# Convolution on the tensor engine: per-chunk semaphores for the u scratch DMAs, and a later schedule for the shifted loads and the conv matmuls

A Trainium2 kernel in raw Bass, reviewed for correctness before it was run.

## The reference

~~~python
import math
import jax, jax.numpy as jnp
from jax import lax
import numpy as np
D_MODEL = 1024
BATCH = 1
SEQ = 256
DEPTH = 2
ATTN_HEADS = 8
HEAD_DIM = 64
ATTN_WIDTH = ATTN_HEADS * HEAD_DIM
CONV_GROUPS = 8
CONV_WIDTH = D_MODEL - ATTN_WIDTH
CONV_KERNEL = 31
MIX_IN = 3 * ATTN_WIDTH + 2 * CONV_WIDTH
ROPE_THETA = 10000.0
MOBA_BLOCK = 256
MOBA_TOPK = 3
MOBA_Q_CHUNK = 32
PEER_HEADS = 8
PEER_NKEYS = 128
PEER_EXPERTS = PEER_NKEYS * PEER_NKEYS
PEER_QDIM = 256
PEER_HALF = PEER_QDIM // 2
PEER_TOPK = 16
PEER_TOK_CHUNK = 128
DEEPNORM_ALPHA = (2 * DEPTH) ** 0.25
DEEPNORM_BETA = (8 * DEPTH) ** -0.25
LN_EPS = 1e-5
kernel_name = "hymba_moba_conformer_peer_deepnorm"
def layer_norm(x, g, b):
    xf = x.astype(jnp.float32)
    mu = jnp.mean(xf, axis=-1, keepdims=True)
    xc = xf - mu
    var = jnp.mean(xc * xc, axis=-1, keepdims=True)
    y = xc * lax.rsqrt(var + LN_EPS) * g.astype(jnp.float32) + b.astype(jnp.float32)
    return y.astype(x.dtype)
def rope_tables(S):
    pos = jnp.arange(S, dtype=jnp.float32)
    inv = jnp.power(ROPE_THETA, -jnp.arange(0, HEAD_DIM, 2, dtype=jnp.float32) / HEAD_DIM)
    ang = pos[:, None] * inv[None, :]
    return jnp.cos(ang), jnp.sin(ang)
def apply_rope(t, cos, sin):
    tf = t.astype(jnp.float32)
    half = HEAD_DIM // 2
    t1, t2 = tf[..., :half], tf[..., half:]
    out = jnp.concatenate([t1 * cos - t2 * sin, t2 * cos + t1 * sin], axis=-1)
    return out.astype(t.dtype)
def split_heads(t, B, S):
    return t.reshape(B, S, ATTN_HEADS, HEAD_DIM).transpose(0, 2, 1, 3)
def moba_attention(q, k, v):
    B, H, S, Dh = q.shape
    nb = -(-S // MOBA_BLOCK)
    sp = nb * MOBA_BLOCK
    pad = ((0, 0), (0, 0), (0, sp - S), (0, 0))
    kb = jnp.pad(k, pad).reshape(B, H, nb, MOBA_BLOCK, Dh)
    vb = jnp.pad(v, pad).reshape(B, H, nb, MOBA_BLOCK, Dh)
    k_mean = jnp.mean(kb.astype(jnp.float32), axis=3)
    gate = jnp.einsum('bhsd,bhnd->bhsn', q.astype(jnp.float32), k_mean)
    q_blk = jnp.arange(S) // MOBA_BLOCK
    fully_past = jnp.arange(nb)[None, :] < q_blk[:, None]
    gate = jnp.where(fully_past, gate, -jnp.inf)
    n_sel = max(1, min(MOBA_TOPK, nb - 1))
    sel_score, sel_idx = lax.top_k(gate, n_sel)
    sel_valid = jnp.isfinite(sel_score)
    nc = S // MOBA_Q_CHUNK
    scale = HEAD_DIM ** -0.5
    b_ix = jnp.arange(B)[:, None, None, None]
    h_ix = jnp.arange(H)[None, :, None, None]
    def to_chunks(a):
        a = a.reshape(B, H, nc, MOBA_Q_CHUNK, *a.shape[3:])
        return jnp.moveaxis(a, 2, 0)
    def chunk_fn(args):
        q_c, idx_c, valid_c, start = args
        k_sel = kb[b_ix, h_ix, idx_c]
        v_sel = vb[b_ix, h_ix, idx_c]
        own = start // MOBA_BLOCK
        k_own = lax.dynamic_index_in_dim(kb, own, axis=2, keepdims=False)
        v_own = lax.dynamic_index_in_dim(vb, own, axis=2, keepdims=False)
        s_sel = jnp.einsum('bhqd,bhqrpd->bhqrp', q_c, k_sel,
                           preferred_element_type=jnp.float32) * scale
        s_sel = jnp.where(valid_c[..., None], s_sel, -jnp.inf)
        s_sel = s_sel.reshape(B, H, MOBA_Q_CHUNK, n_sel * MOBA_BLOCK)
        q_pos = start + jnp.arange(MOBA_Q_CHUNK)
        k_pos = own * MOBA_BLOCK + jnp.arange(MOBA_BLOCK)
        s_own = jnp.einsum('bhqd,bhpd->bhqp', q_c, k_own,
                           preferred_element_type=jnp.float32) * scale
        s_own = jnp.where(k_pos[None, :] <= q_pos[:, None], s_own, -jnp.inf)
        p = jax.nn.softmax(jnp.concatenate([s_sel, s_own], axis=-1), axis=-1).astype(v.dtype)
        p_sel = p[..., :n_sel * MOBA_BLOCK].reshape(B, H, MOBA_Q_CHUNK, n_sel, MOBA_BLOCK)
        p_own = p[..., n_sel * MOBA_BLOCK:]
        return (jnp.einsum('bhqrp,bhqrpd->bhqd', p_sel, v_sel)
                + jnp.einsum('bhqp,bhpd->bhqd', p_own, v_own))
    starts = jnp.arange(nc, dtype=jnp.int32) * MOBA_Q_CHUNK
    out = lax.map(chunk_fn, (to_chunks(q), to_chunks(sel_idx), to_chunks(sel_valid), starts))
    return jnp.moveaxis(out, 0, 2).reshape(B, H, S, Dh)
def conformer_conv(a, gate, w, b, g, beta):
    u = a * jax.nn.sigmoid(gate)
    u = lax.conv_general_dilated(u, w[:, None, :], window_strides=(1,),
                                 padding=[(CONV_KERNEL - 1, 0)],
                                 dimension_numbers=('NWC', 'WIO', 'NWC'),
                                 feature_group_count=CONV_WIDTH) + b
    return jax.nn.silu(layer_norm(u, g, beta))
def peer_ffn(x, w_q, sub_keys, u_tab, v_tab):
    B, S, D = x.shape
    q = (x @ w_q).reshape(B, S, PEER_HEADS, 2, PEER_HALF)
    s = jnp.einsum('bshcd,hckd->bshck', q, sub_keys, preferred_element_type=jnp.float32)
    top_s, top_i = lax.top_k(s, PEER_TOPK)
    comb = top_s[..., 0, :, None] + top_s[..., 1, None, :]
    comb = comb.reshape(B, S, PEER_HEADS, PEER_TOPK * PEER_TOPK)
    best_s, best_c = lax.top_k(comb, PEER_TOPK)
    i1 = jnp.take_along_axis(top_i[..., 0, :], best_c // PEER_TOPK, axis=-1)
    i2 = jnp.take_along_axis(top_i[..., 1, :], best_c % PEER_TOPK, axis=-1)
    expert = (i1 * PEER_NKEYS + i2).reshape(B, S, PEER_HEADS * PEER_TOPK)
    gates = jax.nn.softmax(best_s, axis=-1).reshape(B, S, PEER_HEADS * PEER_TOPK).astype(x.dtype)
    nc = S // PEER_TOK_CHUNK
    def to_chunks(a):
        a = a.reshape(B, nc, PEER_TOK_CHUNK, *a.shape[2:])
        return jnp.moveaxis(a, 1, 0)
    def chunk_fn(args):
        x_c, e_c, g_c = args
        u = u_tab[e_c]
        h = jax.nn.gelu(jnp.einsum('bcd,bced->bce', x_c, u), approximate=False)
        return jnp.einsum('bce,bced->bcd', g_c * h, v_tab[e_c])
    y = lax.map(chunk_fn, (to_chunks(x), to_chunks(expert), to_chunks(gates)))
    return jnp.moveaxis(y, 0, 1).reshape(B, S, D)
def setup_inputs(seed: int = 0) -> dict:
    key = jax.random.key(seed)
    ks = jax.random.split(key, 16)
    f32 = jnp.float32
    x = jax.random.normal(ks[0], (BATCH, SEQ, D_MODEL), f32)
    col_scale = jnp.concatenate([
        jnp.ones((2 * ATTN_WIDTH,), f32),
        jnp.full((ATTN_WIDTH,), DEEPNORM_BETA, f32),
        jnp.ones((2 * CONV_WIDTH,), f32)])
    w_in = jax.random.normal(ks[1], (DEPTH, D_MODEL, MIX_IN), f32) * D_MODEL ** -0.5 * col_scale
    conv_w = jax.random.normal(ks[2], (DEPTH, CONV_KERNEL, CONV_WIDTH), f32) * CONV_KERNEL ** -0.5
    conv_b = 0.01 * jax.random.normal(ks[3], (DEPTH, CONV_WIDTH), f32)
    conv_ln_g = 1.0 + 0.01 * jax.random.normal(ks[4], (DEPTH, CONV_WIDTH), f32)
    conv_ln_b = 0.01 * jax.random.normal(ks[5], (DEPTH, CONV_WIDTH), f32)
    w_out = jax.random.normal(ks[6], (DEPTH, D_MODEL, D_MODEL), f32) * D_MODEL ** -0.5 * DEEPNORM_BETA
    ln1_g = 1.0 + 0.01 * jax.random.normal(ks[7], (DEPTH, D_MODEL), f32)
    ln1_b = 0.01 * jax.random.normal(ks[8], (DEPTH, D_MODEL), f32)
    peer_wq = jax.random.normal(ks[9], (DEPTH, D_MODEL, PEER_HEADS * PEER_QDIM), f32) * D_MODEL ** -0.5
    peer_keys = jax.random.normal(ks[10], (DEPTH, PEER_HEADS, 2, PEER_NKEYS, PEER_HALF), f32) * PEER_HALF ** -0.5
    peer_u = jax.random.normal(ks[11], (DEPTH, PEER_EXPERTS, D_MODEL), f32) * D_MODEL ** -0.5
    peer_v = jax.random.normal(ks[12], (DEPTH, PEER_EXPERTS, D_MODEL), f32) * DEEPNORM_BETA
    ln2_g = 1.0 + 0.01 * jax.random.normal(ks[13], (DEPTH, D_MODEL), f32)
    ln2_b = 0.01 * jax.random.normal(ks[14], (DEPTH, D_MODEL), f32)
    return {"x": x, "w_in": w_in, "conv_w": conv_w, "conv_b": conv_b,
            "conv_ln_g": conv_ln_g, "conv_ln_b": conv_ln_b, "w_out": w_out,
            "ln1_g": ln1_g, "ln1_b": ln1_b, "peer_wq": peer_wq, "peer_keys": peer_keys,
            "peer_u": peer_u, "peer_v": peer_v, "ln2_g": ln2_g, "ln2_b": ln2_b}
def reference(x, w_in, conv_w, conv_b, conv_ln_g, conv_ln_b, w_out, ln1_g, ln1_b,
              peer_wq, peer_keys, peer_u, peer_v, ln2_g, ln2_b):
    B, S, _ = x.shape
    cos, sin = rope_tables(S)
    cuts = [ATTN_WIDTH, 2 * ATTN_WIDTH, 3 * ATTN_WIDTH, 3 * ATTN_WIDTH + CONV_WIDTH]
    for l in range(DEPTH):
        proj = x @ w_in[l]
        q, k, v, a, g = jnp.split(proj, cuts, axis=-1)
        q = apply_rope(split_heads(q, B, S), cos, sin)
        k = apply_rope(split_heads(k, B, S), cos, sin)
        attn = moba_attention(q, k, split_heads(v, B, S))
        attn = attn.transpose(0, 2, 1, 3).reshape(B, S, ATTN_WIDTH)
        conv = conformer_conv(a, g, conv_w[l], conv_b[l], conv_ln_g[l], conv_ln_b[l])
        mixed = jnp.concatenate([attn, conv], axis=-1) @ w_out[l]
        x = layer_norm(DEEPNORM_ALPHA * x + mixed, ln1_g[l], ln1_b[l])
        ffn = peer_ffn(x, peer_wq[l], peer_keys[l], peer_u[l], peer_v[l])
        x = layer_norm(DEEPNORM_ALPHA * x + ffn, ln2_g[l], ln2_b[l])
    return x
_drawn_inputs = setup_inputs
def setup_inputs(seed=0):
    import zlib
    import numpy as np
    out = dict(_drawn_inputs(seed))
    spreads = {}
    factors = {'conv_b': 2.841, 'conv_ln_g': 3.419, 'conv_ln_b': 3.476}
    for name, (base, spread) in spreads.items():
        noise = np.random.default_rng([zlib.crc32(name.encode()), seed]).standard_normal(out[name].shape)
        drawn = base * np.exp(spread * noise) if base else spread * noise
        out[name] = __import__('jax').numpy.asarray(drawn.astype(out[name].dtype))
    for name, factor in factors.items():
        out[name] = (out[name] * factor).astype(out[name].dtype)
    return out
~~~

## The kernel before

This version passed the check below.

Parts that the change does not touch are left out, as marked.

~~~python
from contextlib import ExitStack
import numpy as np
import concourse.bass as bass
from concourse import mybir
P = 128
SEQ, D, DEPTH = 256, 1024, 2
HEADS, DH = 8, 64
AW = HEADS * DH
CW = D - AW
TAPS = 31
PH, NK, TOPK = 8, 128, 16
HC = 2 * PH
ALPHA = (2 * DEPTH) ** 0.25
EPS = 1e-5
SCALE = DH ** -0.5
MASKED = -1e30
LOWEST = -3e38
TT = SEQ // P
KC = D // P
CT = CW // P
PAIRS = HEADS // 2
HALF = D // 2
# ... lines 23 to 28 left out
TILES = V0 + NK
RING = 4
HI_LEAD, LO_LEAD = 3, 2
WHI_LEAD, WLO_LEAD = 2, 1
GROUP = 8
GROUPS = SEQ // GROUP
GROUP_TILES = NK // 2 // GROUPS
TURN_GROUPS = RING // GROUP_TILES
SHIFTS, SHIFTED = 4, 3
STRIP = P // SHIFTS
WINDOW = 288
TAP_STEPS = (2, 8, 8)
assert SHIFTS * TAP_STEPS[-1] == TAPS + 1
PE_SHARE = SHIFTS * TAP_STEPS[0]
REACH = [SHIFTS * (steps - 1) + SEQ for steps in TAP_STEPS]
assert max(REACH) + SHIFTS - 1 <= WINDOW
PER_CHUNK = TAPS + 3
DVE_TAPS = ((0, 0, 4, 3, 4, 4, 4, 3), (4, 6, 4, 6, 2, 0, 6, 4))
assert sum(map(sum, DVE_TAPS)) == 2 * TAPS - PE_SHARE
PROBS_RING = 4
TURNS = NK // RING
LAST = TURNS - 1
TOP_GROUPS = 4
AT_START, AT_NORM = (20, 4), (0, 44)
KEEP_X = 5
SCORE_GROUPS = HC // TOP_GROUPS
PAIR_HEADS = 2
WIDE_TURN, EXP_TURN, CHOSEN_TURN = 7, 8, 14
ADD_LAG, GELU_LAG = RING, RING - 1
G_TURN = TURNS // 2
A_RESTS = ((1, 0, 1, 0),) * 6 + ((1, 1, 1, 0),) * 2
B_RESTS = (0, 1, 1, 0)
C_RESTS = (1, 1, 1)
PARTS = 3
SEG = NK // 2
WIDE, NARROW = 4, 4
WIDE_SUMS = WIDE * TOPK
SUMS = WIDE_SUMS + (TOPK - WIDE) * NARROW
assert (WIDE + 1) * (NARROW + 1) > TOPK
DVE_STEPS = 465
class Signal:
    def __init__(self, ctx, nc, name, per_layer, unit=1, primed=0):
        self.sem = ctx.enter_context(nc.semaphore(name))
# ... lines 72 to 93 left out
def build(nc, x_in, stream, keys_t, conv_p, ln_p, rope, causal, x1_dram, out):
    f32, f32r, u32, bf16 = (mybir.dt.float32, mybir.dt.float32r, mybir.dt.uint32,
                            mybir.dt.bfloat16)
    ALU, ACT = mybir.AluOpType, mybir.ActivationFunctionType
    X = mybir.AxisListType.X
    ds = bass.ds
    ctx = ExitStack()
    with ctx:
# ... lines 102 to 151 left out
        k_t = inside("k_t", 63488, [P, PAIRS, SEQ])
        four_taps = inside("four_taps_of_strips", 68608, [P, SHIFTS, SHIFTED * PER_CHUNK - SHIFTS])
        tri_f = inside("causal_f", 67584, [P, P])
        pr = inside("probs", 73728, [P, PROBS_RING, 3 * P])
        p_t = inside("probs_t", 79872, [P, PROBS_RING, 3 * P])
        shifted = [inside(f"shifted_u{n}", at, [P, SHIFTS, WINDOW])
                   for n, at in enumerate((73728, 86016, 90624))]
        spread = [inside(f"spread_taps{n}", at, [P, SHIFTS, TAP_STEPS[n], STRIP])
                  for n, at in enumerate((79872, 95232, 99328))]
        mixed = inside("mixed", 104448, [P, KC, 2, SEQ], f32r)
# ... lines 162 to 171 left out
        top_i = inside("top_index", t0 + 11264, [P, TT, HC, TOPK])
        best_v = inside("best_values", t0 + 13312, [P, TT, PH, TOPK])
        best_c = inside("best_places", t0 + 14336, [P, TT, PH, TOPK], u32)
        gate = inside("gates", t0 + 15360, [P, TT, PH, TOPK])
        comb = inside("pair_sums", t0, [P, PAIR_HEADS * TT, SUMS])
        comb_rest = inside("pair_sums_rest", t0 + 4096, [P, PAIR_HEADS * TT, SUMS])
        cmp = inside("place_matches", t0, [P, 2, TT, TOPK, TOPK])
        hit = inside("matched_keys", t0 + 4096, [P, 2, TT, TOPK, TOPK])
        def late(name, n, dt=f32):
            return inside(name, s_at + 1024 * n, [P, TT, PH, TOPK], dt)
        e1, e2, row_u, col_u = late("first_keys", 0), late("second_keys", 1), late("row_place", 2, u32), late("column_place", 3, u32)
        row_f, col_f, narrow_u, narrow_f = late("row_place_f", 4), late("column_place_f", 5), late("narrow_place", 6, u32), late("narrow_place_f", 7)
        is_narrow, place_f = late("is_narrow", 8), late("place_f", 9)
        gate_sum = inside("gate_sums", s_at + 10752, [P, TT, PH])
        gate_inv = inside("gate_inverses", s_at + 10816, [P, TT, PH])
        cut = [0]
        def piece(n):
            cut[0] += n
            assert cut[0] <= 160
            return small[:, cut[0] - n:cut[0]]
        row_max, neg_max, row_sum, row_inv = piece(16), piece(16), piece(16), piece(16)
        ln_sum, ln_mean, ln_squares = piece(2 * TT), piece(TT), piece(TT)
        ln_std, ln_rstd, eps = piece(TT), piece(TT), piece(1)
        strip_sum, strip_part = piece(STRIP), piece(STRIP)
        bank = [ctx.enter_context(nc.psum_tensor(f"bank{n}", [P, 512], f32)) for n in range(8)]
        acc_banks = bank[0:4]
        ring_banks = bank[4:8]
        ag_banks = [bank[2 * c:2 * c + 2] for c in range(CT)]
        conv_banks = {1: bank[5], 2: bank[7], 3: bank[6]}
        mean_bank, var_bank, pt_bank, pv_bank = bank[0], bank[1], bank[4], bank[5]
        score_banks = bank[6:8]
        def signal(name, per_layer, unit=1, primed=0):
            return Signal(ctx, nc, name, per_layer, unit, primed)
        raw_in = [signal(f"raw_in{j}", TILES // RING, 16) for j in range(RING)]
        hi_done = signal("hi_done", TILES)
        lo_done = [signal(f"lo_done{j}", TILES // RING) for j in range(RING)]
        tile_used = signal("tile_used", TILES, primed=RING)
        x_loaded = [signal(f"x_loaded{t}", 1, 16) for t in range(TT)]
        consts_made = signal("consts_made", 1)
        pool_setup = signal("pool_setup", 1)
        x_ready = signal("x_ready", 2 * TT, primed=2 * TT)
        xt_used = signal("first_chunks_used", 1)
        first_summed = signal("first_tokens_summed", 2)
        half_summed = signal("second_tokens_half_summed", 2)
        rope_in, ln1_in = signal("rope_in", 1, 16), signal("ln1_params_in", 2, 16)
        conv_in = signal("conv_params_in", 1, 16)
        keys_in = signal("keys_in", 1, 16)
        ln2_in = signal("ln2_params_in", 2, 16)
        xt_ps, xt_hi, xt_lo = signal("xt_ps", 8), signal("xt_hi", 8), signal("xt_lo", 8)
        sig_done, conv_u = signal("sigmoid_done", CT), signal("conv_u", CT)
        rotated, v_done = signal("rotated", 2 * TT), signal("v_done", TT)
        qk_ps, qk_done = signal("qk_t_ps", 4), signal("qk_t_done", 4)
        sc_ps = signal("scores_ps", HEADS)
        masks_made, eps_made = signal("masks_made", 2), signal("eps_made", 1)
        max_done, exp_done = signal("max_done", HEADS), signal("exp_done", 2 * HEADS)
        pr_done, pt_ps = signal("probs_done", HEADS), signal("probs_t_ps", HEADS)
        pt_done, pv_ps = signal("probs_t_done", HEADS), signal("pv_ps", PAIRS)
        mix_hi, mix_lo = signal("mixed_hi", PAIRS), signal("mixed_lo", PAIRS)
        mix_conv_hi, mix_conv = signal("mixed_conv_hi", CT), signal("mixed_conv", CT)
        acc_done, mean_ps = signal("conv_done", 1), signal("conv_mean_ps", 1)
        centred, sq_done = signal("conv_centred_done", 1), signal("conv_squares_done", 1)
        var_ps, var_done = signal("conv_var_ps", 1), signal("conv_var_done", 1)
        std_done, normed = signal("conv_std_done", 1), signal("conv_normed", CT)
        silu_done = signal("silu_done", CT)
        ln_meaned, ln_squared = signal("ln_mean", 2 * TT), signal("ln_squares", 2 * TT)
        ln_root = signal("ln_root", 2 * TT)
        x1_ready = signal("x1_ready", 2 * TT)
        x1_kept, x1_back = signal("x1_in_dram", TT, 16), signal("x1_back", TT, 16)
        u_kept = signal("u_in_dram", SHIFTED, 16)
        shifted_in = signal("shifted_u_in", SHIFTED * SHIFTS, 16)
        four_taps_in = signal("four_taps_in", SHIFTS, 16)
        strips_summed = signal("strip_sums", SHIFTS - 1)
        spread_made, conv_ps = signal("spread_taps_made", SHIFTED), signal("conv_ps", SHIFTED)
        conv_out = signal("conv_ps_out", 2)
        qp_done, sp_ps = signal("peer_q_done", HC), signal("peer_scores_ps", TT * 4)
        s_done = signal("peer_scores_done", TT * 4)
        best_done, gate_exp = signal("best_done", 1), signal("gate_exp", 1)
        chosen, chosen_ps = signal("chosen", 1), signal("chosen_t_ps", TT)
        tables = signal("chosen_tables", TT)
        n_wide = NK - RING * WIDE_TURN
        u_half, u_added = signal("u_half_kept", n_wide), signal("u_added", n_wide)
        gelu_done = signal("gelu_done", NK, primed=RING)
        hot_done, gated_done = signal("onehots_done", 2 * GROUPS), signal("gated_done", 2 * GROUPS)
        blocks_made = signal("key_blocks_made", 5)
        g_ps, w_done = signal("gate_matrix_ps", 2 * GROUPS), signal("w_done", 2 * GROUPS, primed=2)
        whi_done, wlo_done = signal("w_hi_done", NK), signal("w_lo_done", NK)
        out_done = signal("out_done", 1, 16)
        act_held = ctx.enter_context(nc.semaphore("act_held"))
        pe_held = ctx.enter_context(nc.semaphore("pe_held"))
        dve_held = ctx.enter_context(nc.semaphore("dve_held"))
        pool_held = ctx.enter_context(nc.semaphore("pool_held"))
        dve_steps = ctx.enter_context(nc.semaphore("dve_steps"))
        block = ctx.enter_context(nc.Block())
        @block.sync
        def _(sp):
            def load(turn, rows, j):
                sp.wait_ge(*lo_done[j](0, turn))
                sp.dma_start(raw[:, j, :], stream[ds((RING * rows + j) * P, P), :])\
                  .then_inc(*raw_in[j].one)
            sp.dma_start(raw[:, 0, :], stream[0:P, :]).then_inc(*raw_in[0].one)
            for t in range(TT):
                sp.dma_start(x[:, t, :], x_in[t * P:(t + 1) * P, :]).then_inc(*x_loaded[t].one)
            for j in range(1, RING):
                sp.dma_start(raw[:, j, :], stream[j * P:(j + 1) * P, :]).then_inc(*raw_in[j].one)
            turns = TILES // RING
            attn, conv = WO0 // RING, WO0 // RING + 1
            for layer in range(DEPTH):
                first = layer * turns
                if layer:
                    sp.wait_ge(*tile_used(layer - 1, TILES))
                sp.dma_start(conv_sb[:, :, :], conv_p[ds(layer * P, P), :]).then_inc(*conv_in.one)
                for s in range(SHIFTS):
                    column = (CT - SHIFTED) * PER_CHUNK + s
                    sp.dma_start(four_taps[s * STRIP:(s + 1) * STRIP, :, :],
                                 conv_p[ds(layer * P, P),
                                        column:column + SHIFTED * PER_CHUNK - SHIFTS]
                                 .rearrange("(b c) n -> c b n", c=STRIP))\
                      .then_inc(*four_taps_in.one)
                sp.dma_start(rope_sb[:, :, :, :], rope).then_inc(*rope_in.one)
                with sp.Fori(first + 1, first + attn) as turn:
                    for j in range(RING):
                        load(turn, turn, j)
                for turn, rows in ((attn, conv), (conv, attn)):
                    for j in range(RING):
                        load(first + turn, first + rows, j)
                with sp.Fori(first + conv + 1, first + turns + (layer + 1 < DEPTH)) as turn:
                    for j in range(RING):
                        load(turn, turn, j)
            for t in range(TT):
                for c in range(2):
                    cols = slice(c * HALF, (c + 1) * HALF)
                    sp.wait_ge(*x_ready(DEPTH - 1, 2 * t + c + 1))
                    sp.dma_start(out[t * P:(t + 1) * P, cols], x[:, t, cols])\
                      .then_inc(*out_done.one)
            sp.wait_ge(*out_done(0, 2 * TT))
        @block.gpsimd
        def _(pool):
            nc.gpsimd.iota(iota[:, :], pattern=[[1, P]], base=0, channel_multiplier=0,
# ... lines 310 to 316 left out
            nc.gpsimd.affine_select(out=ident[:, :], in_=ident[:, :], compare_op=ALU.not_equal,
                                    fill=1.0, base=0, pattern=[[-1, P]], channel_multiplier=1)\
              .then_inc(*consts_made.one)
            def diagonal(s):
                return ident[:, s * STRIP:(s + 1) * STRIP]
            pool.wait_ge(*consts_made(0, 1))
            nc.gpsimd.tensor_tensor(strip_sum[:, :], diagonal(0), diagonal(1), ALU.add)\
              .then_inc(*strips_summed.one)
            pool.wait_ge(*strips_summed(0, 1))
            nc.gpsimd.tensor_tensor(strip_part[:, :], strip_sum[:, :], diagonal(2), ALU.add)\
              .then_inc(*strips_summed.one)
            pool.wait_ge(*strips_summed(0, 2))
            nc.gpsimd.tensor_tensor(strip_sum[:, :], strip_part[:, :], diagonal(3), ALU.add)\
              .then_inc(*strips_summed.one)
            for layer in range(DEPTH):
                def w_rest(i, j):
                    pool.wait_ge(*whi_done(layer, RING * i + (j + 1)))
                    nc.gpsimd.tensor_tensor(
                        ws[:, j, 1, :], h[:, ds(i * (RING * SEQ) + j * SEQ, SEQ)],
                        ws[:, j, 0, :].bitcast(f32), ALU.subtract).then_inc(*wlo_done.one)
                with pool.Fori(0, TURNS) as i:
                    for j in range(RING):
                        w_rest(i, j)
        @block.scalar
        def _(act):
            act.wait_ge(*consts_made(0, 1))
            for _ in range(RING):
                act.sem_inc(gelu_done.sem, 1)
            for layer in range(DEPTH):
                def head(turn, j):
                    turn, j = turn + j // RING, j % RING
                    act.wait_ge(*raw_in[j](layer, turn + 1))
                    act.wait_ge(*tile_used(layer, RING * turn + (j - RING + 1)))
                    nc.scalar.activation(hi[:, j, :], raw[:, j, :], ACT.Copy).then_inc(*hi_done.one)
                def x_heads(done):
                    for c in range(4):
                        act.wait_ge(*xt_ps(layer, done + c + 1))
                        nc.scalar.activation(
                            xt[:, 2 * c:2 * c + 2, 0, :],
                            ring_banks[c][:, :].rearrange("p (k t) -> p k t", k=2), ACT.Copy)\
                          .then_inc(*xt_hi.one)
                def root(which, t):
                    act.wait_ge(*ln_meaned(layer, TT * which + t + 1))
                    nc.scalar.activation(ln_spare[:, :], res[:, t, :], ACT.Square,
                                         bias=ln_mean[:, t:t + 1],
                                         accum_out=ln_squares[:, t:t + 1])\
                      .then_inc(*ln_squared.one)
                    act.wait_ge(*ln_squared(layer, TT * which + t + 1))
                    nc.scalar.activation(ln_std[:, t:t + 1], ln_squares[:, t:t + 1], ACT.Sqrt,
                                         scale=1.0 / D, bias=eps[:, :]).then_inc(*ln_root.one)
                if layer == 0:
                    act.wait_ge(*eps_made(0, 1))
                if layer == 0:
                    head(0, AG0)
                x_heads(0)
                for n in range(AG0 + (2 if layer else 1), AG0 + HI_LEAD):
                    head(0, n)
                def qk_transposed(c):
                    act.wait_ge(*qk_ps(layer, c + 1))
                    nc.scalar.activation((q_t, k_t)[c // 2][:, 2 * (c % 2):2 * (c % 2) + 2, :],
                                         acc_banks[c][:, :]
                                         .rearrange("p (k t) -> p k t", k=2),
                                         ACT.Copy).then_inc(*qk_done.one)
                def kept_columns(n, s=0, width=WINDOW):
                    return x1_dram[0:P, n * WINDOW + s:n * WINDOW + s + width]
                def keep_u(n):
                    act.wait_ge(*conv_u(layer, CT - SHIFTED + n + 1))
                    act.dma_start(kept_columns(n), u_pad[:, CT - SHIFTED + n, :])\
                       .then_inc(*u_kept.one)
                def load_shifted(n):
                    act.wait_ge(*u_kept(layer, n + 1))
                    for s in range(SHIFTS):
                        act.dma_start(shifted[n][s * STRIP:(s + 1) * STRIP, :, 0:REACH[n]],
                                      kept_columns(n, s, REACH[n])
                                      .rearrange("(b c) t -> c b t", c=STRIP))\
                           .then_inc(*shifted_in.one)
                for n in range(AG0, QKV0):
                    head(0, n + HI_LEAD)
                    c = (n - AG0) // 2
                    if (n - AG0) % 2:
                        act.wait_ge(*tile_used(layer, n + 1))
                        nc.scalar.activation(sg[:, c, :], ag_banks[c][1][:, 0:SEQ],
                                             ACT.Sigmoid).then_inc(*sig_done.one)
                    if n == AG0 + 4:
                        keep_u(0)
                    if n == AG0 + 5:
                        load_shifted(0)
                    if n == AG0 + 6:
                        keep_u(1)
                load_shifted(1)
                def conv_from_ps(c):
                    act.wait_ge(*conv_ps(layer, c))
                    nc.scalar.activation(acc[:, c, :], conv_banks[c][:, 0:SEQ], ACT.Identity,
                                         scale=1.0, bias=conv_sb[:, c, TAPS:TAPS + 1])\
                      .then_inc(*conv_out.one)
                for m in range(KC):
                    head(0, QKV0 + m + HI_LEAD)
                    if m == 0:
                        keep_u(2)
                    if m == 1:
                        load_shifted(2)
                    if m == 4:
                        conv_from_ps(2)
                    if m == 6:
                        conv_from_ps(3)
                    if m == KC - 1:
                        qk_transposed(0)
                        qk_transposed(1)
                head(0, WO0 - 1)
                act.dma_start(ln1_g[:, :], ln_p[ds(layer * 4, 1), :].to_broadcast([P, D]))\
                   .then_inc(*ln1_in.one)
                act.dma_start(ln1_b[:, :], ln_p[ds(layer * 4 + 1, 1), :].to_broadcast([P, D]))\
                   .then_inc(*ln1_in.one)
                def probs_transposed(g):
                    act.wait_ge(*pt_ps(layer, g + 1))
                    nc.scalar.activation(p_t[:, g % PROBS_RING, :], pt_bank[:, 0:3 * P], ACT.Copy)\
                      .then_inc(*pt_done.one)
                def pv_heads(pair):
                    act.wait_ge(*pv_ps(layer, pair + 1))
                    nc.scalar.activation(mixed[:, pair, 0, :], pv_bank[:, 0:SEQ], ACT.Copy)\
                      .then_inc(*mix_hi.one)
                def exps(g):
                    act.wait_ge(*max_done(layer, g + 1))
                    slot = g % PROBS_RING
                    for t, (c0, c1) in enumerate(((0, P), (P, 3 * P))):
                        nc.scalar.activation(pr[:, slot, c0:c1], score_banks[g % 2][:, c0:c1],
                                             ACT.Exp, scale=SCALE,
                                             bias=neg_max[:, 2 * g + t:2 * g + t + 1],
                                             accum_out=row_sum[:, 2 * g + t:2 * g + t + 1])\
                          .then_inc(*exp_done.one)
                act.wait_ge(*centred(layer, 1))
                nc.scalar.activation(sq[:, :, :], xc[:, :, :], ACT.Square)\
                  .then_inc(*sq_done.one)
                nc.scalar.preload_act_table(ACT.Sqrt)
                head(0, WO0)
                act.wait_ge(*var_done(layer, 1))
                nc.scalar.activation(rstd[:, 0, :], rstd[:, 1, :], ACT.Sqrt)\
                  .then_inc(*std_done.one)
                nc.scalar.preload_act_table(ACT.Silu)
                for c in range(CT):
                    act.wait_ge(*normed(layer, c + 1))
                    nc.scalar.activation(sq[:, c, :], xc[:, c, :], ACT.Silu,
                                         bias=conv_sb[:, c, TAPS + 2:TAPS + 3],
                                         scale=conv_sb[:, c, TAPS + 1:TAPS + 2])\
                      .then_inc(*silu_done.one)
                    act.wait_ge(*silu_done(layer, c + 1))
                    nc.scalar.activation(mixed[:, PAIRS + c, 0, :], sq[:, c, :], ACT.Copy)\
                      .then_inc(*mix_conv_hi.one)
                    if c == 0:
                        qk_transposed(2)
                        qk_transposed(3)
                nc.scalar.preload_act_table(ACT.Exp)
                exps(0)
                act.wait_ge(*tile_used(layer, WO0))
                for t in range(TT):
                    nc.scalar.activation(v_sb[:, t, :], bank[4 + t][:, :], ACT.Copy)\
                      .then_inc(*v_done.one)
                exps(1)
                head(0, WO0 + 1)
                for g in range(HEADS):
                    probs_transposed(g)
                    if g + 2 < HEADS:
                        exps(g + 2)
                    if g < 2:
                        head(0, WO0 + 2 + g)
                    if g >= 2 and g % 2 == 0:
                        pv_heads(g // 2 - 1)
                        head(0, WO0 + PAIRS + g // 2 - 1)
# ... lines 485 to 603 left out
        def _(dve):
# ... lines 605 to 619 left out
            for layer in range(DEPTH):
# ... lines 621 to 716 left out
                def spread_taps():
                    dve.wait_ge(*four_taps_in(layer, SHIFTS))
                    dve.wait_ge(*strips_summed(0, SHIFTS - 1))
                    past = slice(PER_CHUNK + TAPS - SHIFTS + 1, SHIFTED * PER_CHUNK - SHIFTS,
                                 PER_CHUNK)
                    step(vec.memset(four_taps[(SHIFTS - 1) * STRIP:, :, past], 0.0))
                    step.settle()
                    for n, count in enumerate(TAP_STEPS):
                        first = n * PER_CHUNK
                        taps_of = slice(first, first + SHIFTS * (count - 1) + 1, SHIFTS)
                        shape = [P, SHIFTS, count, STRIP]
                        vec.tensor_tensor(
                            spread[n][:, :, :, :],
# ... lines 730 to 1070 left out
        def _(pe):
# ... lines 1072 to 1076 left out
            for layer in range(DEPTH):
# ... lines 1078 to 1108 left out
                                pe.wait_ge(*xt_hi(layer, before + k // 2 + 1))
                            mm(dst, weight(0, n % RING, k), xt[:, k, 0, :], start=k == 0,
                               stop=False)
                    for n, dst in enumerate(dsts, n0):
                        for k in range(KC):
                            if n == n0 and k % 2 == 0:
                                pe.wait_ge(*xt_lo(layer, before + k // 2 + 1))
                            mm(dst, weight(0, n % RING, k), xt[:, k, 1, :], start=False,
                               stop=False)
                        pe.wait_ge(*lo_done[n % RING](layer, n // RING + 1))
                        for k in range(KC):
                            last = mm(dst, weight(1, n % RING, k), xt[:, k, 0, :], start=False,
                                      stop=k == KC - 1)
                        last.then_inc(*tile_used.one)
                def tokens_by_tile(t, slot, stationary, chunks, banks, first, final):
                    for n, (k, col, c) in enumerate(chunks):
                        dst, cols = banks[c][:, :], slice(col, col + HALF)
                        begin = first and n < len(banks)
                        end = final and n >= len(chunks) - len(banks)
                        mm(dst, stationary(0, t, k), hi[:, slot, cols], start=begin, stop=False)
                        mm(dst, stationary(0, t, k), lo[:, slot, cols], start=False, stop=False)
                        last = mm(dst, stationary(1, t, k), hi[:, slot, cols], start=False,
                                  stop=end)
                    return last
                def by_tile(slot, stationary, chunks, banks, first, final):
                    for t in range(TT):
                        last = tokens_by_tile(t, slot, stationary, chunks, banks[t], first, final)
                    last.then_inc(*tile_used.one)
                def last_tiles(wait, stationary):
                    halves = [(0, 0, 0), (0, HALF, 1)]
                    def piece_of(t, j, chunks):
                        return tokens_by_tile(
                            t, j, lambda part, t, k: stationary(part, t, j), chunks,
                            model_banks[t], False, j == RING - 1)
                    for j in range(RING):
                        wait(j)
                        last = piece_of(0, j, halves)
                    last.then_inc(*first_summed.one)
                    for c in range(2):
                        for j in range(RING):
                            last = piece_of(1, j, halves[c:c + 1])
                            if c == 1:
                                last.then_inc(*tile_used.one)
                            elif j == RING - 1:
                                last.then_inc(*half_summed.one)
                def x_part(part, t, k):
                    return xt[:, k, part, t * P:(t + 1) * P]
                def mixed_part(part, t, k):
                    return mixed[:, k, part, t * P:(t + 1) * P]
                model_banks = [[acc_banks[2 * t], acc_banks[2 * t + 1]] for t in range(TT)]
                transpose_x(x_ready, 2 * TT, AT_NORM if layer else AT_START)
                def qk_transposed(c):
                    src = (q_sb, k_sb)[c // 2]
                    pe.wait_ge(*rotated(layer, 2 if c < 2 else 4))
                    for k in range(2):
                        pair = 2 * (c % 2) + k
                        for t in range(TT):
                            last = nc.tensor.transpose(
                                acc_banks[c][:, k * SEQ + t * P:k * SEQ + (t + 1) * P],
                                src[:, t, pair * P:(pair + 1) * P], ident[:, :])
                    last.then_inc(*qk_ps.one)
                early = 2 if layer else 1
                first_by_x(AG0, [ag_banks[0][e][:, 0:SEQ] for e in range(early)], 0)
                for n in range(AG0 + early, QKV0):
                    pe.wait_ge(*lo_done[n % RING](layer, n // RING + 1))
                    tile_by_x(n % RING, ag_banks[(n - AG0) // 2][(n - AG0) % 2][:, 0:SEQ])
                def conv_chunk(n):
                    pe.wait_ge(*spread_made(layer, n + 1))
                    pe.wait_ge(*shifted_in(layer, SHIFTS * (n + 1)))
                    dst = conv_banks[CT - SHIFTED + n]
                    for k in range(TAP_STEPS[n]):
                        for b in range(SHIFTS):
                            last = mm(dst[b * STRIP:(b + 1) * STRIP, 0:SEQ], spread[n][:, b, k, :],
                                      shifted[n][:, b, SHIFTS * k:SHIFTS * k + SEQ],
                                      start=k == 0, stop=k == TAP_STEPS[n] - 1)
                    last.then_inc(*conv_ps.one)
                def qkv_tile(n):
                    g, m = (n - QKV0) // 4, (n - QKV0) % 4
                    pe.wait_ge(*lo_done[n % RING](layer, n // RING + 1))
                    by_tile(n % RING, x_part, [(2 * m, 0, 0), (2 * m + 1, HALF, 0)],
                            [[bank[2 * g]], [bank[2 * g + 1]]], m == 0, m == 3)
                for m in range(KC):
                    if m % 4 == 0:
                        pe.wait_ge(*conv_u(layer, m // 4 + 1))
                    qkv_tile(QKV0 + m)
                    if m == 0:
                        pe.wait_ge(*conv_u(layer, CT))
                    if m in (0, 2, 4):
                        conv_chunk(m // 2)
                    if m == KC - 2:
                        qk_transposed(0)
                        qk_transposed(1)
                def scores(g):
                    if g >= 2:
                        pe.wait_ge(*exp_done(layer, 2 * (g - 1)))
                    dst = score_banks[g % 2]
                    rows = slice(DH * (g % 2), DH * (g % 2) + DH)
                    mm(dst[:, 0:P], ident_b[:, :], tri[:, :], start=True, stop=False)
                    mm(dst[:, 0:P], q_t[rows, g // 2, 0:P], k_t[rows, g // 2, 0:P],
                       start=False, stop=True)
                    mm(dst[:, P:3 * P], q_t[rows, g // 2, P:2 * P], k_t[rows, g // 2, :],
                       start=True, stop=False)
                    mm(dst[:, 2 * P:3 * P], ident_b[:, :], tri[:, :], start=False, stop=True)\
                      .then_inc(*sc_ps.one)
                def probs_transposed(g):
                    pe.wait_ge(*pr_done(layer, g + 1))
                    if g >= 1:
                        pe.wait_ge(*pt_done(layer, g))
                    for c in range(3):
                        last = nc.tensor.transpose(pt_bank[:, c * P:(c + 1) * P],
                                                   pr[:, g % PROBS_RING, c * P:(c + 1) * P],
                                                   ident[:, :])
                    last.then_inc(*pt_ps.one)
                def weighted_values(pair):
                    if pair:
                        pe.wait_ge(*mix_lo(layer, pair))
                    for e in range(2):
                        g = 2 * pair + e
                        pe.wait_ge(*pt_done(layer, g + 1))
                        rows, cols = slice(DH * e, DH * e + DH), slice(g * DH, (g + 1) * DH)
                        mm(pv_bank[rows, 0:SEQ], v_sb[:, 0, cols],
                           p_t[:, g % PROBS_RING, 0:2 * P], start=True, stop=False)
                        last = mm(pv_bank[rows, P:SEQ], v_sb[:, 1, cols],
                                  p_t[:, g % PROBS_RING, 2 * P:3 * P], start=False, stop=True)
                    last.then_inc(*pv_ps.one)
                def conv_project(c, t):
                    n = WO0 + c
                    pe.wait_ge(*mix_conv(layer, c + 1))
                    pe.wait_ge(*lo_done[n % RING](layer, n // RING + 1))
                    last = tokens_by_tile(t, n % RING, mixed_part,
                                          [(PAIRS + c, 0, 0), (PAIRS + c, HALF, 1)],
                                          model_banks[t], c == 0, False)
                    if t == TT - 1:
                        last.then_inc(*tile_used.one)
                pe.wait_ge(*qk_done(layer, 2))
                pe.wait_ge(*conv_out(layer, 2))
                pe.wait_ge(*acc_done(layer, 1))
                for c in range(CT):
                    last = mm(mean_bank[:, 0:SEQ], ones[:, :], acc[:, c, :], start=c == 0,
                              stop=c == CT - 1)
                last.then_inc(*mean_ps.one)
                qkv_tile(WO0 - 4)
                pe.wait_ge(*sq_done(layer, 1))
                for c in range(CT):
                    last = mm(var_bank[:, 0:SEQ], ones[:, :], sq[:, c, :], start=c == 0,
                              stop=c == CT - 1)
                last.then_inc(*var_ps.one)
                qkv_tile(WO0 - 3)
                qk_transposed(2)
                qk_transposed(3)
                qkv_tile(WO0 - 2)
                pe.wait_ge(*qk_done(layer, 4))
                scores(0)
                scores(1)
                qkv_tile(WO0 - 1)
                conv_project(0, 0)
# ... lines 1265 to 1395 left out
def kernel(x, w_in, conv_w, conv_b, conv_ln_g, conv_ln_b, w_out, ln1_g, ln1_b,
# ... lines 1397 to 1400 left out
    L = DEPTH
# ... lines 1402 to 1419 left out
    args = [nc.dram_tensor(f"in_{name}", a.shape, mybir.dt.float32, kind="ExternalInput").ap()
            for name, a in arrays.items()]
    result = nc.dram_tensor("result", (SEQ, D), mybir.dt.float32, kind="ExternalOutput").ap()
    x1_dram = nc.dram_tensor("x1_kept", (SEQ, D), mybir.dt.float32, kind="Internal").ap()
# ... lines 1424 to 1427 left out
~~~

## The change

The three convolution chunks that go through DRAM scratch and the tensor engine each get their own completion semaphore for the store of u and for the four shifted loads. With those in place, the scalar engine can issue the last store before it loads chunk 1. The conv matmuls move one projection tile later, to tiles 1, 3 and 5, so that the tensor engine need not stall on loads still in flight.

~~~diff
--- before.py
+++ after.py
@@ -236,10 +236,10 @@
         ln_meaned, ln_squared = signal("ln_mean", 2 * TT), signal("ln_squares", 2 * TT)
         ln_root = signal("ln_root", 2 * TT)
         x1_ready = signal("x1_ready", 2 * TT)
         x1_kept, x1_back = signal("x1_in_dram", TT, 16), signal("x1_back", TT, 16)
-        u_kept = signal("u_in_dram", SHIFTED, 16)
-        shifted_in = signal("shifted_u_in", SHIFTED * SHIFTS, 16)
+        u_kept = [signal(f"u_in_dram{n}", 1, 16) for n in range(SHIFTED)]
+        shifted_in = [signal(f"shifted_u_in{n}", SHIFTS, 16) for n in range(SHIFTED)]
         four_taps_in = signal("four_taps_in", SHIFTS, 16)
         strips_summed = signal("strip_sums", SHIFTS - 1)
         spread_made, conv_ps = signal("spread_taps_made", SHIFTED), signal("conv_ps", SHIFTED)
         conv_out = signal("conv_ps_out", 2)
@@ -381,16 +381,16 @@
                     return x1_dram[0:P, n * WINDOW + s:n * WINDOW + s + width]
                 def keep_u(n):
                     act.wait_ge(*conv_u(layer, CT - SHIFTED + n + 1))
                     act.dma_start(kept_columns(n), u_pad[:, CT - SHIFTED + n, :])\
-                       .then_inc(*u_kept.one)
+                       .then_inc(*u_kept[n].one)
                 def load_shifted(n):
-                    act.wait_ge(*u_kept(layer, n + 1))
+                    act.wait_ge(*u_kept[n](layer, 1))
                     for s in range(SHIFTS):
                         act.dma_start(shifted[n][s * STRIP:(s + 1) * STRIP, :, 0:REACH[n]],
                                       kept_columns(n, s, REACH[n])
                                       .rearrange("(b c) t -> c b t", c=STRIP))\
-                           .then_inc(*shifted_in.one)
+                           .then_inc(*shifted_in[n].one)
                 for n in range(AG0, QKV0):
                     head(0, n + HI_LEAD)
                     c = (n - AG0) // 2
                     if (n - AG0) % 2:
@@ -402,9 +402,8 @@
                     if n == AG0 + 5:
                         load_shifted(0)
                     if n == AG0 + 6:
                         keep_u(1)
-                load_shifted(1)
                 def conv_from_ps(c):
                     act.wait_ge(*conv_ps(layer, c))
                     nc.scalar.activation(acc[:, c, :], conv_banks[c][:, 0:SEQ], ACT.Identity,
                                          scale=1.0, bias=conv_sb[:, c, TAPS:TAPS + 1])\
@@ -412,9 +411,10 @@
                 for m in range(KC):
                     head(0, QKV0 + m + HI_LEAD)
                     if m == 0:
                         keep_u(2)
-                    if m == 1:
+                        load_shifted(1)
+                    if m == 2:
                         load_shifted(2)
                     if m == 4:
                         conv_from_ps(2)
                     if m == 6:
@@ -1173,9 +1173,9 @@
                     pe.wait_ge(*lo_done[n % RING](layer, n // RING + 1))
                     tile_by_x(n % RING, ag_banks[(n - AG0) // 2][(n - AG0) % 2][:, 0:SEQ])
                 def conv_chunk(n):
                     pe.wait_ge(*spread_made(layer, n + 1))
-                    pe.wait_ge(*shifted_in(layer, SHIFTS * (n + 1)))
+                    pe.wait_ge(*shifted_in[n](layer, SHIFTS))
                     dst = conv_banks[CT - SHIFTED + n]
                     for k in range(TAP_STEPS[n]):
                         for b in range(SHIFTS):
                             last = mm(dst[b * STRIP:(b + 1) * STRIP, 0:SEQ], spread[n][:, b, k, :],
@@ -1190,11 +1190,11 @@
                 for m in range(KC):
                     if m % 4 == 0:
                         pe.wait_ge(*conv_u(layer, m // 4 + 1))
                     qkv_tile(QKV0 + m)
-                    if m == 0:
+                    if m == 1:
                         pe.wait_ge(*conv_u(layer, CT))
-                    if m in (0, 2, 4):
+                    if m in (1, 3, 5):
                         conv_chunk(m // 2)
                     if m == KC - 2:
                         qk_transposed(0)
                         qk_transposed(1)
~~~

## The check

The check is the build for the chip, then a run in the instruction-level simulator with its race detector on. The run must end, and the outputs must be finite and agree with the reference within bounds. The ways it can end:

A. it passes
B. a data race: two accesses to the same memory (SBUF, PSUM or DRAM) that nothing orders, a PSUM bank conflict among them
C. a semaphore race: a wait that different increments can meet, or an increment or clear that is not ordered with a wait and can change what the wait sees
D. deadlock or hang: instructions wait on each other for ever, whether the build finds the cycle, the simulator stops, or the run times out
E. NaN or inf turns up in an output or on the way
F. wrong values: finite, but they differ from the reference by more than the check allows
G. a read of memory that was never written or still holds another tile's data, or an access out of bounds
H. the build refuses the kernel: no space, an operand or instruction that the hardware rules do not allow, or a check of the builder such as low-precision accumulation
I. the chip stops the program with an error

## The review, before the run

**Semaphore counts.** `u_kept[n]` has `per_layer` 1 and unit 16. One `keep_u(n)` per layer raises it by 16, and `u_kept[n](layer, 1)` asks for 16, then 32.

`shifted_in[n]` has `per_layer` SHIFTS = 4. Four DMAs add 64 per layer, and `shifted_in[n](layer, SHIFTS)` asks for 64, then 128. Each wait needs every increment issued so far on its semaphore, so no partial set can meet it.

The split is needed. `keep_u(2)` is now issued before `load_shifted(1)` waits, so a shared count of 32 could have mixed bytes of stores 1 and 2. The DMA page of the Trainium skill warns of exactly that for two DMAs in flight on one semaphore. The visible code holds about 91 semaphores and gains four. The new names are unique.

**DRAM scratch.** `kept_columns(n, s, REACH[n])` for n=1 covers columns 288+s to 288+s+284. At s=3 it ends at 575. `keep_u(2)` starts at 576, so the store and the loads now in flight together are disjoint. Each load still follows its own store through `u_kept[n]`.

**Deadlock, traced over tiles QKV0+m.** `head(0, QKV0+m+3)` on the scalar engine needs tile QKV0+m-1 used.
- m=0: `keep_u(2)` needs `conv_u` 4, which comes from the gate tiles alone. `load_shifted(1)` needs a store issued at AG0+6.
- m=2: the head needs tile QKV0+1, then `load_shifted(2)` is issued. PE reaches `conv_chunk(2)` only after tile QKV0+5, whose head is issued in this same trip.
- m=4: `conv_from_ps(2)` needs `conv_chunk(1)`, which PE runs after tile QKV0+3. That tile's head went out at m=0 and its loads at m=0.
- m=6: `conv_from_ps(3)` needs `conv_chunk(2)`, after tile QKV0+5. Heads up to QKV0+9 are already issued.
- m=7: `qk_transposed(0)` needs PE at m=6, after all chunks.

`conv_chunk(0)` now sits behind tile QKV0+1. A cycle would need the vector engine to wait for `conv_ps` 1 before making lo for QKV0+1. With LO_LEAD = 2 that lo should precede the projection trips. By `DVE_TAPS`, 22 taps fall in the gate phase. Those vector lines are not shown; this is the place that deserves the least trust.

**PSUM.** The q group stays open in banks 0 and 1 over m=0..3, and the k group in banks 2 and 3 over m=4..7. The conv chunks use banks 5, 7 and 6, so no `start` clears an open group's bits.

`pe.wait_ge(*conv_u(layer, CT))` moves to m=1 together with the first conv matmul, so it still precedes any write to bank 5. Tile QKV0+1 writes only banks 0 and 1, covered by `conv_u` 1. Banks 2 and 3 keep their own wait at m=4. Bank 5 is reused for v only after `acc_done`, and banks 6 and 7 for scores only after `conv_out` 2.

**SBUF reuse.** `shifted[0]` and `spread[0]` share bytes with `pr` and `p_t`. Their next writers follow the scores, which follow every conv chunk in PE order. `shifted[1]`, `shifted[2]`, `spread[1]` and `spread[2]` lie at 86016..103424, below `mixed` at 104448. The loads move only later, so the hazard against the previous layer's readers does not get worse. A hidden writer that took `tile_used` of QKV0+3 as proof that chunk 1 was finished would now race, but no shown line does so.

**Ordering of the ln1 loads.** They follow `conv_from_ps(3)` in the scalar stream, as before.

**Numerics, shapes and layouts.** Operands, access patterns and summation order within each bank are unchanged. No new region is read, so unwritten reads are no more likely than before.

**Hidden callers.** Any unseen `u_kept(...)` or `shifted_in(...)` would now fail at build, because lists are not callable. All visible uses are converted.

Chances: A 92%, B 2.5%, C 1.5%, D 2%, E 0.3%, F 0.5%, G 0.4%, H 0.6%, I 0.2%.

Forecast: A

## The result

The version passed the check. It also gave the right result on a Trainium2 chip.

## An earlier try

An earlier version of this change failed with a semaphore race:

~~~text
SemaphoreRace: Activation (I-566) waits for semaphore $160 u_in_dram >= 32, which can be met by Activation (I-554) (incremented it to 32) and also by Activation (I-564) (incremented it to 48): on hardware the wait may pass after either.
~~~

From that version to this one:

~~~diff
--- before.py
+++ after.py
@@ -231,20 +231,20 @@
         acc_done, mean_ps = signal("conv_done", 1), signal("conv_mean_ps", 1)
         centred, sq_done = signal("conv_centred_done", 1), signal("conv_squares_done", 1)
         var_ps, var_done = signal("conv_var_ps", 1), signal("conv_var_done", 1)
         std_done, normed = signal("conv_std_done", 1), signal("conv_normed", CT)
         silu_done = signal("silu_done", CT)
         ln_meaned, ln_squared = signal("ln_mean", 2 * TT), signal("ln_squares", 2 * TT)
         ln_root = signal("ln_root", 2 * TT)
         x1_ready = signal("x1_ready", 2 * TT)
         x1_kept, x1_back = signal("x1_in_dram", TT, 16), signal("x1_back", TT, 16)
-        u_kept = signal("u_in_dram", SHIFTED, 16)
-        shifted_in = signal("shifted_u_in", SHIFTED * SHIFTS, 16)
+        u_kept = [signal(f"u_in_dram{n}", 1, 16) for n in range(SHIFTED)]
+        shifted_in = [signal(f"shifted_u_in{n}", SHIFTS, 16) for n in range(SHIFTED)]
         four_taps_in = signal("four_taps_in", SHIFTS, 16)
         strips_summed = signal("strip_sums", SHIFTS - 1)
         spread_made, conv_ps = signal("spread_taps_made", SHIFTED), signal("conv_ps", SHIFTED)
         conv_out = signal("conv_ps_out", 2)
         qp_done, sp_ps = signal("peer_q_done", HC), signal("peer_scores_ps", TT * 4)
         s_done = signal("peer_scores_done", TT * 4)
         best_done, gate_exp = signal("best_done", 1), signal("gate_exp", 1)
         chosen, chosen_ps = signal("chosen", 1), signal("chosen_t_ps", TT)
         tables = signal("chosen_tables", TT)
@@ -376,26 +376,26 @@
                     nc.scalar.activation((q_t, k_t)[c // 2][:, 2 * (c % 2):2 * (c % 2) + 2, :],
                                          acc_banks[c][:, :]
                                          .rearrange("p (k t) -> p k t", k=2),
                                          ACT.Copy).then_inc(*qk_done.one)
                 def kept_columns(n, s=0, width=WINDOW):
                     return x1_dram[0:P, n * WINDOW + s:n * WINDOW + s + width]
                 def keep_u(n):
                     act.wait_ge(*conv_u(layer, CT - SHIFTED + n + 1))
                     act.dma_start(kept_columns(n), u_pad[:, CT - SHIFTED + n, :])\
-                       .then_inc(*u_kept.one)
+                       .then_inc(*u_kept[n].one)
                 def load_shifted(n):
-                    act.wait_ge(*u_kept(layer, n + 1))
+                    act.wait_ge(*u_kept[n](layer, 1))
                     for s in range(SHIFTS):
                         act.dma_start(shifted[n][s * STRIP:(s + 1) * STRIP, :, 0:REACH[n]],
                                       kept_columns(n, s, REACH[n])
                                       .rearrange("(b c) t -> c b t", c=STRIP))\
-                           .then_inc(*shifted_in.one)
+                           .then_inc(*shifted_in[n].one)
                 for n in range(AG0, QKV0):
                     head(0, n + HI_LEAD)
                     c = (n - AG0) // 2
                     if (n - AG0) % 2:
                         act.wait_ge(*tile_used(layer, n + 1))
                         nc.scalar.activation(sg[:, c, :], ag_banks[c][1][:, 0:SEQ],
                                              ACT.Sigmoid).then_inc(*sig_done.one)
                     if n == AG0 + 4:
                         keep_u(0)
@@ -1168,19 +1168,19 @@
                                 src[:, t, pair * P:(pair + 1) * P], ident[:, :])
                     last.then_inc(*qk_ps.one)
                 early = 2 if layer else 1
                 first_by_x(AG0, [ag_banks[0][e][:, 0:SEQ] for e in range(early)], 0)
                 for n in range(AG0 + early, QKV0):
                     pe.wait_ge(*lo_done[n % RING](layer, n // RING + 1))
                     tile_by_x(n % RING, ag_banks[(n - AG0) // 2][(n - AG0) % 2][:, 0:SEQ])
                 def conv_chunk(n):
                     pe.wait_ge(*spread_made(layer, n + 1))
-                    pe.wait_ge(*shifted_in(layer, SHIFTS * (n + 1)))
+                    pe.wait_ge(*shifted_in[n](layer, SHIFTS))
                     dst = conv_banks[CT - SHIFTED + n]
                     for k in range(TAP_STEPS[n]):
                         for b in range(SHIFTS):
                             last = mm(dst[b * STRIP:(b + 1) * STRIP, 0:SEQ], spread[n][:, b, k, :],
                                       shifted[n][:, b, SHIFTS * k:SHIFTS * k + SEQ],
                                       start=k == 0, stop=k == TAP_STEPS[n] - 1)
                     last.then_inc(*conv_ps.one)
                 def qkv_tile(n):
                     g, m = (n - QKV0) // 4, (n - QKV0) % 4
~~~

## Why

**The stores' semaphore decides.** The earlier try ran the same schedule; the printed difference to the final version touches only `u_kept`, `shifted_in` and their uses. It failed on the wait for `u_in_dram >= 32`.

With three stores per layer on one semaphore, `act.wait_ge(*u_kept(layer, n + 1))` asks for 16·2 = 32 in layer 0 at n = 1. The second store, `keep_u(1)`, brings the count to 32, and `keep_u(2)` brings it to 48. The message names exactly these two values.

**What the old order had given.** Before the change the scalar engine went store 0, wait 16, store 1, wait 32, store 2, wait 48. Each wait stood ahead of the next store in one instruction stream, so no later increment could meet it. Moving `load_shifted(1)` behind `keep_u(2)` put two stores in flight before the wait for 32. The DMA page of the Trainium skill says that engine completions of a later DMA can then fill the count of an earlier one. The shifted loads could have read scratch columns whose store had not fully landed.

**Why it holds now.** `act.wait_ge(*u_kept[n](layer, 1))` asks for 16 and then 32 on a semaphore that only chunk n's store raises, once per layer. No other store can help it over the threshold. A wait is still required although store and loads share a queue: a load reads bytes from DRAM that the store writes.

**The shifted loads.** Four DMAs share `shifted_in[n]`, and PE asks for all four: 64, then 128. Sharing is harmless there, because the wait equals the sum of all four in the layer, and the next layer's loads stand behind `conv_from_ps(3)`, which follows PE's waits. In the new schedule one `shifted_in` for all chunks was open to the same fault as `u_kept`: no line shown orders chunk 2's loads behind chunk 1's loads or behind PE's wait of 128 for chunk 1, so their increments could help to meet it. Whether the check would have refused that is not shown: the earlier try had the shared form, but its report names only `u_in_dram`, and the version before passed with it.

**Disjoint scratch.** Chunk 1's loads end at column 288 + 3 + 284 = 575, while the third store begins at 576. The two may overlap in time without touching.

**No cycle in the lines shown.** On the scalar engine, `load_shifted(1)` at m = 0 and `load_shifted(2)` at m = 2 both stand before `conv_from_ps(2)` at m = 4. PE runs chunk 1 after tile QKV0+3, whose head was issued at m = 0, and chunk 2 after QKV0+5, whose head was issued at m = 2.

**PSUM.** `pe.wait_ge(*conv_u(layer, CT))` moved to m = 1 along with `conv_chunk(0)`, so bank 5 is still drained of its gate projection before the first conv matmul.

**Slips that would have broken it (all not run).**
- Keeping `n + 1` as the argument on the split semaphore: layer 0 would ask for 32 at n = 1, where one store gives 16, and the scalar engine would hang.
- Keeping `SHIFTS * (n + 1)` on PE: 128 asked for chunk 1 against 64 arriving, so PE would hang.
- Moving `load_shifted(1)` behind `conv_from_ps(2)`: the scalar engine would wait for chunk 1, and PE for loads standing later in the scalar stream.

**Not settled.** The vector engine's order of lo parts and conv taps, and the Signal class's own arithmetic, are not printed. The pass shows that they agree with the new schedule, not by which line. No run shows what the change did to time.

## On a chip

The version also gave the right result on a Trainium2 chip, so for that run nothing is left open about the result. That the DMA engines finish independently and each add to the semaphore rests on the DMA page of the Trainium skill. The earlier try is not shown on a chip, so whether its race would have given wrong values there is not run.

## The review in hindsight

The forecast was right. The deciding step was: "`keep_u(2)` is now issued before `load_shifted(1)` waits, so a shared count of 32 could have mixed bytes of stores 1 and 2." The earlier try failed on that very count, 32 against 48, and the split answers it.

One step was left unsaid and one flaw is real. The reason the review gave for "The split is needed" names only the stores. It holds for `shifted_in` too, since no line shown orders chunk 2's loads behind chunk 1's loads or behind PE's wait for chunk 1, but no run shows that split to be needed: the version before passed the check without it, in the old order.

The flaw is that the DRAM paragraph checked only columns among the chunks. The names `x1_kept` and `x1_dram` suggest that the same tensor later holds the normalised activations, and the review did not say why that store cannot overtake `load_shifted(2)`, which now issues later. The data path suggests an answer: those activations follow the output projection, which stands behind the conv chunks and their `shifted_in[n]` waits in PE order.

The place named as least trusted, the vector engine's order, was a fair open point; the pass closed it.

## What to carry to other kernels

When a DMA moves ahead of a wait on the semaphore it increments, check whether that wait is a partial sum: if a later increment can now also meet it, the order that one engine's program had given is gone. Where DMAs that can be in flight together are waited for separately, give each its own semaphore; where several share one, check that each wait asks for the sum of every increment that can help to meet it. When a semaphore is split, recompute the count per layer and every wait's argument together.
